# A change to a kernel

A Trainium2 kernel in raw Bass. Each change is traced through the code before it is run; then its result is given, and at the end why.

## The inputs

From the reference program:

~~~python
D_MODEL = 1024
BATCH = 1
SEQ = 256
DEPTH = 2
DEC_BATCH = 8
DEC_SEQ = 4
PAST_LEN = 1024
PAGE_SIZE = 128
HEAD_DIM = 64
ROT_DIM = HEAD_DIM // 4
ROPE_THETA = 500000.0
EPS = 1e-6
BLK = 128
NEG = -1e30
H_A = 8
Q_LORA = 384
KV_LORA = 256
NOPE_A = 64
ROPE_A = 32
V_A = 64
MLA_SCALE = (NOPE_A + ROPE_A) ** -0.5
H_B = 8
DIL_PATTERNS = ((128, 1), (512, 4), (2048, 16))
B_WINDOW = 2048
H_C = 16
KV_C = 4
C_WINDOW = 128
F_DENSE = 2816
N_EXPERTS = 8
TOP_K = 2
F_EXPERT = 3584
N_AB = (DEPTH + 1) // 2
N_C = DEPTH // 2
OFF_KV = Q_LORA
OFF_KR = Q_LORA + KV_LORA
OFF_B = Q_LORA + KV_LORA + ROPE_A
D_IN_AB = OFF_B + 3 * H_B * HEAD_DIM
D_CAT_AB = H_A * V_A + H_B * HEAD_DIM
D_QKV_C = (H_C + 2 * KV_C) * HEAD_DIM
kernel_name = 'hybrid_mla_dilated_swa_sink_moe_step'
F32 = jnp.float32
~~~

The reference program's inputs, by name, type and shape:

~~~text
x_prompt: float32 [1, 256, 1024]
x_sample: float32 [8, 4, 1024]
c_prompt: float32 [1, 1024]
c_sample: float32 [8, 1024]
cache_mla_ckv: float32 [1, 80, 128, 256]
cache_mla_krope: float32 [1, 80, 128, 32]
cache_b_k: float32 [1, 8, 1024, 8, 64]
cache_b_v: float32 [1, 8, 1024, 8, 64]
cache_c_k: float32 [1, 8, 128, 4, 64]
cache_c_v: float32 [1, 8, 128, 4, 64]
page_table: int32 [8, 8]
w_ada: float32 [2, 1024, 6144]
b_ada: float32 [2, 6144]
g_pre_mix: float32 [2, 1024]
g_post_mix: float32 [2, 1024]
g_pre_ffn: float32 [2, 1024]
g_post_ffn: float32 [2, 1024]
w_in_ab: float32 [1, 1024, 2208]
g_q_a: float32 [1, 384]
w_q_b: float32 [1, 384, 768]
g_kv_a: float32 [1, 256]
w_kv_b: float32 [1, 256, 8, 128]
w_out_ab: float32 [1, 1024, 1024]
w_ffd_in: float32 [1, 1024, 5632]
w_ffd_out: float32 [1, 2816, 1024]
w_qkv_c: float32 [1, 1024, 1536]
sinks_c: float32 [1, 16]
w_out_c: float32 [1, 1024, 1024]
w_router: float32 [1, 1024, 8]
b_router: float32 [1, 8]
w_moe_in: float32 [1, 8, 1024, 7168]
w_moe_out: float32 [1, 8, 3584, 1024]
~~~

## The kernel

This version passes the check below. Parts that the changes do not touch are left out, as marked.

~~~python
from contextlib import ExitStack
import numpy as np
import concourse.bass as bass
from concourse import mybir
F32 = mybir.dt.float32
I32 = mybir.dt.int32
U32 = mybir.dt.uint32
ALU = mybir.AluOpType
ACT = mybir.ActivationFunctionType
AX_X = mybir.AxisListType.X
D, P, KD = 1024, 128, 8
NTP, NB, TS = 256, 8, 4
NS = NB * TS
NT = NTP + NS
# ... lines 15 to 25 left out
MLA_SCALE = float(NOPE + RA) ** -0.5
HD_SCALE = float(HD) ** -0.5
# ... lines 28 to 43 left out
C_CM = C_RB + 3 * 32
C_EPS = C_CM + 128
NCST = C_EPS + 1
M_A, M_B, M_C, M_SB, M_NA, M_NB = 0, 384, 768, 1152, 1152 + BCOLS, 1152 + BCOLS + 256
NMSK = M_NB + 4 * 32
def shape_constants():
# ... lines 50 to 56 left out
    c[:, C_EPS] = EPS
    pos = [np.arange(128), 128 + np.arange(128), PAST + np.arange(128) % TS]
# ... lines 59 to 64 left out
    r = np.arange(64) % TS
# ... lines 66 to 79 left out
    t = (p % TS)[:, None]
    m[:, M_SB:M_SB + BCOLS] = count(PAST + t - keys[None])
    kb, kt = np.arange(NS)[None] // TS, np.arange(NS)[None] % TS
    for b in range(NB):
# ... lines 84 to 89 left out
GROUPS = ("B", "A", "B", "A")
# ... lines 91 to 95 left out
def ring_plan():
# ... lines 97 to 118 left out
    done = {k: n for n, k in enumerate((x[0], x[1]) for x in order + plan[-33:])}
    at, slot, before, arrived, total = {}, {}, {}, {}, [0] * NSLOT
    holds = [None] * NSLOT
    for n, (kind, j, dmas) in enumerate(plan):
        i = n if n < NSLOT else min(range(NSLOT), key=lambda i: done[holds[i]])
        before[n] = None if n < NSLOT else at[holds[i]]
# ... lines 125 to 138 left out
def build(nc, t_in, t_out):
    plan, at, slot, before, arrived = ring_plan()
# ... lines 141 to 148 left out
    with ctx:
        def sb(name, shape, dt=F32):
            return ctx.enter_context(nc.sbuf_tensor(name, shape, dt))
        def sem(name):
            return ctx.enter_context(nc.semaphore(name))
        big = sb("big", [P, NSLOT * SLOT + MIX])
        ring = big[:, 0:NSLOT * SLOT].rearrange("p (s n) -> p s n", s=NSLOT)
        mix = big[:, NSLOT * SLOT:NSLOT * SLOT + MIX]
        xT = sb("xT", [P, KD, NT])
        work = sb("work", [P, 3 * KD * NT])
        z = sb("z", [P, 6624])
# ... lines 160 to 165 stand in the diff
        gqkv = sb("gqkv", [P, QL + KV])
        vecT = sb("vecT", [P, 160])
        csT = sb("csT", [P, KD, CB])
        sinks = sb("sinks", [P, HC])
        nsinks = sb("nsinks", [P, HC])
        sinkr = sb("sinkr", [64, 1])
        nsinkr = sb("nsinkr", [64, 1])
        brout = sb("brout", [P, NE])
        wrout = sb("wrout", [P, KD, NE])
        ptab = sb("ptab", [1, NB * NPG], I32)
        nmax = sb("nmax", [P, 4, 2])
        lsum = sb("lsum", [P, 4, 4])
        rl = sb("rl", [P, 4, 2])
        ss = sb("ss", [P, 3, 6])
        hT = work[:, 0:2304].rearrange("p (k n) -> p k n", k=KD)
        fT = work[:, 2304:4608].rearrange("p (k n) -> p k n", k=KD)
        sq = work[:, 4608:6912].rearrange("p (k n) -> p k n", k=KD)
# ... lines 183 to 196 left out
        qls = z[:, 5664:6176].rearrange("p (c b n) -> p c b n", c=2, b=NB)
        qhs = z[:, 6176:6432].rearrange("p (b n) -> p b n", b=NB)
# ... lines 199 to 219 left out
        kcT_c = wukT.rearrange("p h c -> p (h c)").rearrange("p (b j n) -> p b j n", b=NB, j=2)
# ... lines 221 to 230 left out
        qbd0 = qbd.rearrange("p (j b n) -> p j b n", b=NB, j=4)
        qbd1 = qbd.rearrange("p (b j n) -> p b j n", b=NB, j=2)
# ... lines 233 to 247 left out
        rest_rows, rest_put = work[:, 1024:2048], tail[:, KD * CAP + NT:KD * CAP + 2 * NT]
        gpl = work[:, 2 * D:2 * D + 2]
        cnt_i = work[0:1, 2 * D + 8:2 * D + 16].bitcast(I32)
        htok = [work[:, 4608:4608 + D], work[:, 4608 + D:4608 + 2 * D], o_or_q[:, 0:D]]
        pick = o_or_q[:, D:D + 3 * PICK].rearrange("p (t n) -> p t n", t=3)
        E_BANK = ((0, 1, 2, 1), (3, 1, 2, 1))
        G_BANK = (0, 1, 2)
        logit = rt[:, 0:24].rearrange("p (t n) -> p t n", t=3)
        top = rt[:, 24:48].rearrange("p (t n) -> p t n", t=3)
        topi = rt[:, 48:72].bitcast(U32).rearrange("p (t n) -> p t n", t=3)
        topf = rt[:, 72:78].rearrange("p (t n) -> p t n", t=3)
        gate = rt[:, 84:96].rearrange("p (t n) -> p t n", t=3)
        oh = rt[:, 96:144].rearrange("p (w t n) -> p w t n", w=2, t=3)
        mask = rt[:, 144:168].rearrange("p (t n) -> p t n", t=3)
        gates = rt[:, 168:195].rearrange("p (n t) -> p n t", t=3)
# ... lines 263 to 269 left out
        ps = ctx.enter_context(nc.psum_tensor("ps", [P, 8 * 512], F32))
        def bank(i, n=512, at_=0, rows=P):
            return ps[0:rows, 512 * i + at_:512 * i + at_ + n]
        ident = cst[:, C_ID:C_ID + 128]
        ones = cst[:, C_ONE:C_ONE + 128]
        iota_c = cst[:, C_IC:C_IC + PICK]
# ... lines 276 to 281 left out
        sq_done, sq_added, stat_done, std_done = sem("squares_done"), sem("squares_added"), sem("sums_done"), sem("std_done")
        h_part, h_done, x_upd = sem("h_before_shift"), sem("h_done"), sem("x_updated")
# ... lines 284 to 301 left out
        y_tp, y_cp, s_out = sem("y_transposed"), sem("y_copied"), sem("stored")
        s_out0 = sem("stored_layer0")
        s_out1 = sem("stored_layer1")
        chain_v = sem("vector_chain")
# ... lines 306 to 310 left out
        e_t, e_tc = sem("e_act_turned"), sem("e_act_turned_copied")
        e_oeA, e_oeV, e_tp = sem("e_outT_copied_act"), sem("e_outT_copied_vec"), sem("e_out_tokens_ready")
        e_ocA, e_ocV = sem("e_out_copied_act"), sem("e_out_copied_vec")
        e_cb, e_add = sem("combine_done"), sem("combine_added")
# ... lines 315 to 320 stand in the diff
        s_mx, s_ex, s_rl = sem("group_max_done"), sem("group_exp_done"), sem("group_sum_inverted")
        s_tp, s_pcA, s_pcV = sem("group_probs_transposed"), sem("group_probsT_copied_act"), sem("group_probsT_copied_vec")
        s_pv, s_o, s_oc = sem("group_values_used"), sem("group_rows_done"), sem("group_rows_copied")
        s_ot, s_of = sem("group_rows_turned"), sem("group_out_copied")
# ... lines 325 to 352 left out
        def t_copies(engine, copy, act, t0, t1):
            for t in range(t0, t1):
# ... lines 355 to 375 left out
        unit_at = {unit: u for u, unit in enumerate(units)}
        used = []
        for kind, j, _n in plan:
            g = j // 3
            used.append({
# ... lines 381 to 383 left out
                "qkv_c": (z_done, 18 + 3 * j), "c_cache": (pv_done, unit_at["Cs", NB - 1] + 1), "out_c": (f_done, 20 + 4 * j),
# ... lines 385 to 390 left out
        def _(sp):
            sp.dma_start(xtok[:, 0:2, :], t_in["x_prompt"][0].rearrange("(t p) d -> p t d", p=P)).then_inc(s_xload, 16)
            sp.dma_start(cst[:, :], t_in["cst"][:, :]).then_inc(s_xload, 16)
            sp.dma_start(xtok[0:NS, 2, :], t_in["x_sample"].rearrange("b t d -> (b t) d")).then_inc(s_xload, 16)
# ... lines 395 to 397 left out
            for i, name in enumerate(("g_pre_mix", "g_post_mix", "g_pre_ffn", "g_post_ffn")):
# ... lines 399 to 517 left out
        def _(gp):
            nc.gpsimd.memset(wukT[64:128, :, :], 0.0).then_inc(w_zero, 1)
            gp.dma_start(ptab[:, :], t_in["page_table"].rearrange("b g -> (b g)").rearrange("(a n) -> a n", a=1)).then_inc(s_pt, 16)
            gp.dma_start(gqkv[:, 0:QL], t_in["g_q_a"].broadcast_to([P, QL])).then_inc(s_ld, 16)
            gp.dma_start(gqkv[:, QL:QL + KV], t_in["g_kv_a"].broadcast_to([P, KV])).then_inc(s_ld, 16)
            gp.dma_start(sinks[:, :], t_in["sinks_c"].broadcast_to([P, HC])).then_inc(s_ld, 16)
            gp.dma_start(brout[:, :], t_in["b_router"].broadcast_to([P, NE])).then_inc(s_ld, 16)
            with nc.allow_non_contiguous_dma(reason="64 single values"):
                gp.dma_start(sinkr[:, :], t_in["sinks_c"].rearrange("a (h o) -> h a o", o=1).broadcast_to([HC, TS, 1])).then_inc(s_ld, 16)
# ... lines 527 to 537 left out
            store(t_out["s_ckv"][:, :], z_ckv[0:NS, 2, :], s_out0)
            store(t_out["s_kr"][:, :], z_kr[0:NS, 2, 64:96], s_out0)
            store(t_out["s_bk"][:, :], z_qk[0:NS, 2, 512:1024], s_out0)
            store(t_out["s_bv"][:, :], z_v[0:NS, 2, :], s_out0)
# ... lines 542 to 557 left out
            store(t_out["s_ck"][:, :], z_c[0:NS, 2, 1024:1280], s_out1)
            store(t_out["s_cv"][:, :], z_c[0:NS, 2, 1280:1536], s_out1)
# ... lines 560 to 563 left out
            for kk in range(2):
                cols = slice(512 * kk, 512 * kk + 512)
                gp.wait_ge(y_cp, 3 * kk + 3)
                for t in range(2):
                    store(t_out["y_prompt"][128 * t:128 * t + 128, cols], htok[t][:, cols], s_out)
                store(t_out["y_sample"][:, cols], htok[2][0:NS, cols], s_out)
# ... lines 570 to 573 left out
        def _(pe):
            mm, tp = nc.tensor.matmul, nc.tensor.transpose
            def landed(kind, j):
                pe.wait_ge(s_in[slot_of(kind, j)], arrived[at[(kind, j)]])
# ... lines 578 to 589 stand in the diff
                        before_last()
                    for g in range(NT_ADA):
                        last = mm(ps[CB * g:CB * g + CB, 512 * b:512 * b + WA], csT[:, k, :], w[:, k, WA * g:WA * g + WA],
                                  start=(k == 0), stop=(k == KD - 1))
                last.then_inc(ada_done, 1)
            def ada_turn(b, rows):
                for m in range(WA // P):
                    last = tp(bank(b, CB * NT_ADA, CB * NT_ADA * m), rows[:, 128 * m:128 * m + 128],
                              ident[0:CB * NT_ADA, 0:CB * NT_ADA])
                last.then_inc(ada_tp, 1)
            def ada0():
                def can_turn(i, q, first):
                    pe.wait_ge(ada_row, 4 * i + (q + 1))
                    if q >= 2 or not first:
# ... lines 604 to 606 left out
                def round_(i, first):
                    for q in range(4):
                        pe.wait_ge(s_in[q], 16 * i + 16)
                        if q >= 2 or not first:
                            pe.wait_ge(ada_row, 4 * i + (q - 1))
                        w = ring[:, q, :].rearrange("p (k m) -> p k m", k=KD)
                        if first and q == 0:
                            ada_rows(w, 4)
                            continue
                        before = (i, q - 1, first) if q else (i - 1, 3, False)
# ... lines 617 to 636 left out
            for k in range(KD):
                if k >= 2:
                    pe.wait_ge(x_cp, k - 1)
                for t, (t0, n) in enumerate(TILES):
                    last = tp(bank(k % 2, n, t0), xtok[0:n, t, 128 * k:128 * k + 128], ident[0:n, 0:n])
                last.then_inc(x_tp, 1)
            pe.wait_ge(c_silu, 1)
            for k in range(KD):
                last = tp(bank(2, 9, 9 * k), cstok[:, 128 * k:128 * k + 128], ident[0:9, 0:9])
            pe.wait_ge(s_ldm, 5 * 16)
            tp(bank(3, 96), vecA, ident[0:96, 0:96])
            tp(bank(3, 64, 96), vecB, ident[0:64, 0:64]).then_inc(c_tp, 1)
            sums(0)
            pe.wait_ge(c_cp, 2)
            ada0()
            nt = 0
            def t_bank():
                if nt >= 4:
# ... lines 655 to 660 stand in the diff
                for q in range(4):
                    h, c = 2 * hp + q // 2, q % 2
                    last = tp(bank(b, 128, 128 * q, 64), kvb[:, c, 128 * h:128 * h + 64], ident)
                last.then_inc(t_done, 1)
                nt += 1
            def sample_rows(b, x, w, width, k, nk):
                for g, c0, c in pieces(width):
                    last = mm(piece(b, g, c), x, w[:, c0:c0 + c], start=(k == 0), stop=(k == nk - 1))
                return last
            nz = 0
            for j, w in enumerate((384, 288, 512, 512, 512)):
                landed("in_ab", j)
                wt = chunk("in_ab", j, 0, 8 * w).rearrange("p (k m) -> p k m", k=KD)
                for t, (t0, n) in enumerate(TILES):
                    if nz >= 4:
                        pe.wait_ge(z_cp, nz - 3)
                    for k in range(KD):
                        if nz == 0:
                            pe.wait_ge(h_done, k + 1)
                        if n < P:
                            last = sample_rows(nz % 4, hT[:, k, t0:t0 + n], wt[:, k, :], w, k, KD)
                        else:
                            last = mm(bank(nz % 4, w), hT[:, k, t0:t0 + n], wt[:, k, :], start=(k == 0), stop=(k == KD - 1))
                    last.then_inc(z_done, 1)
                    nz += 1
            def tp_tiles(src, m):
                nonlocal nt
                b = t_bank()
                for t, (t0, n) in enumerate(TILES):
                    last = tp(bank(b, n, t0, m), src(t, n), ident[0:n, 0:n])
# ... lines 691 to 710 left out
            for k in range(3):
                for g in range(4):
                    last = mm(piece(0, g, 192), qnT[:, k, NTP:NT], wt[:, k, 192 * g:192 * g + 192], start=(k == 0), stop=(k == 2))
# ... lines 714 to 733 left out
            def key_turn(s, i):
# ... lines 735 to 743 left out
                for f in range(FILLS[s]):
# ... lines 745 to 748 left out
                    if GROUPS[s] == "B":
                        off = 1024 * f + 512 * (i % 2) if i < 4 else 512 * f
                        for j in range(4):
                            last = tp(bank(bk, 128, 128 * j), chunk("bk", 3 * g + i // 2, off + 128 * j, 128), ident)
                    elif f < 2:
                        for q in range(4):
                            last = tp(bank(bk, 128, 128 * q), chunk("mla", 2 * g + i // 4, 1024 * (i % 4) + 512 * f + 128 * q, 128), ident)
                    else:
                        last = tp(bank(bk, 128), krb[:, 128 * i:128 * i + 128], ident)
# ... lines 758 to 793 left out
            def group_turn(s):
# ... lines 795 to 798 left out
                tp(bank(1, 128, 0, 32), s_scores[:, w:w + 32], ident).then_inc(s_tp, 1)
            def group_values(s, part):
# ... lines 801 to 816 left out
                if part:
                    v = z_v[0:NS, 2, :] if GROUPS[s] == "B" else z_ckv[0:NS, 2, :]
                    k0 = s_width(s)
                    mm(bank(0, w), pT[0:NS, k0:k0 + 128], v, start=False, stop=True, skip_group_check=True).then_inc(s_o, 1)
            def group_rows_turn(s):
                pe.wait_ge(s_oc, s + 1)
                for j in range(out_width(s) // 128):
                    last = tp(bank(1, 128, 128 * j), s_scores[:, 128 * j:128 * j + 128], ident)
                last.then_inc(s_ot, 1)
            def unit_scores(u):
# ... lines 827 to 831 left out
                if kind in ("Ap", "Bp", "Cp"):
                    for qt, (c0, nk) in enumerate(((0, 128), (128, 256))):
# ... lines 834 to 845 left out
                else:
                    keys = kcT_c[:, i, :, :]
                    for c0, n, kk, k0 in ((0, 128, keys, 0), (128, 32, kT1, NTP)):
                        for j in range(2):
                            last = mm(bank(score_bank(u), n, c0, 64), qbd1[:, i, j, :], kk[:, j, k0:k0 + n], start=(j == 0), stop=(j == 1))
                last.then_inc(sc_done, 1)
            def unit_transposes(u):
# ... lines 853 to 861 left out
                if n == 128:
                    for q in range(3):
                        last = tp(bank(b, 128, 128 * (q if q == 0 else 1 + (q - 1))), sc[:, 128 * q:128 * q + 128], ident)
                else:
                    nk = ktiles_of[kind]
                    for q in range(nk):
                        last = tp(bank(b, n, n * q), sc[0:n, 128 * q:128 * q + 128], ident[0:n, 0:n])
                    last = tp(bank(b, n, n * nk, 32), sc[0:n, 128 * nk:128 * nk + 32], ident[0:n, 0:n])
# ... lines 870 to 907 left out
            def late_rows(j, k0, k1):
                if k0 == 0:
                    landed("ada1", j)
                    if j % 3 == 0:
                        pe.wait_ge(ada_add, 12 + j)
                w = chunk("ada1", j, 0, 4096).rearrange("p (k m) -> p k m", k=KD)
                r0, c0 = 64 * (j % 3 // 2), 3072 + WA * (j % 3 % 2)
                for k in range(k0, k1):
                    for g in range(NT_ADA):
                        last = mm(ps[r0 + CB * g:r0 + CB * g + CB, c0:c0 + WA], csT[:, k, :], w[:, k, WA * g:WA * g + WA],
                                  start=(k == 0), stop=(k == KD - 1))
                if k1 == KD:
                    last.then_inc(ada_done, 1)
            def late_turns(j0):
                pe.wait_ge(ada_row, 12 + j0 + 3)
                for j in range(j0, j0 + 3):
                    i = j - j0
                    for m in range(WA // P):
                        last = tp(bank(6, 64, 128 * i + 64 * m), late_row[i][:, 128 * m:128 * m + 128], ident[0:64, 0:64])
                    last.then_inc(ada_tp, 1)
# ... lines 928 to 943 stand in the diff
                key_turn(0, 1)
                for s in range(4):
                    for i in range(KT_OF[s]):
                        if 1 <= i < KT_OF[s] - 1:
# ... lines 948 to 974 left out
            def attention1():
                kt_n = [NFILL // 2, NFILL // 2]
                landed("c_cache", 0)
                for b in range(NB):
                    par = b % 2
                    pe.wait_ge(kt_cp[par], kt_n[par])
                    for j in range(2):
                        last = tp(bank(7 - par, 128, 128 * j), chunk("c_cache", 0, 256 * b + 128 * j, 128), ident)
# ... lines 983 to 1027 left out
            for j in range(3):
                landed("qkv_c", j)
                wt = chunk("qkv_c", j, 0, 4096).rearrange("p (k m) -> p k m", k=KD)
                for t, (t0, n) in enumerate(TILES):
                    if nz >= 19:
                        pe.wait_ge(z_cp, nz - 3)
                    for k in range(KD):
                        if nz == 15:
                            pe.wait_ge(h_done, 16 + k + 1)
                        if n < P:
                            last = sample_rows(nz % 4, hT[:, k, t0:t0 + n], wt[:, k, :], 512, k, KD)
                        else:
                            last = mm(bank(nz % 4), hT[:, k, t0:t0 + n], wt[:, k, :], start=(k == 0), stop=(k == KD - 1))
# ... lines 1041 to 1045 left out
            mm(bank(7, 4), ident, ones[:, 0:4], start=True, stop=True).then_inc(e_o, 1)
# ... lines 1047 to 1053 left out
            pe.wait_ge(bd_rdy, 2)
            attention1()
            pe.wait_ge(pv_cp, NU)
            mm(bank(3, 4), ident, ones[:, 0:4], start=True, stop=True).then_inc(e_o, 4)
# ... lines 1058 to 1064 stand in the diff
                        pe.wait_ge(h_done, 24 + k + 1)
                    last = mm(bank(0, 8, 8 * t, n), hT[:, k, t0:t0 + n], wrout[:, k, :], start=(k == 0), stop=(k == KD - 1))
            last.then_inc(lg_done, 1)
            for t, (t0, n) in enumerate(TILES):
                for kk in range(2):
                    i = 2 * t + kk
                    if i >= 2:
                        pe.wait_ge(htok_cp, i - 1)
                    for k in range(4):
                        last = tp(bank(4 + i % 2, 128, 128 * k, n), hT[:, 4 * kk + k, t0:t0 + n], ident)
                    last.then_inc(htok_tp, 1)
            pe.wait_ge(msk_done, 1)
            for t in range(3):
                for tt in range(t + 1):
                    last = mm(bank(1, 8, 8 * t), cst[:, C_UP:C_UP + 128] if tt == t else ones, mask[:, tt, :],
                              start=(tt == 0), stop=(tt == t))
            for tt in range(3):
                last = mm(bank(1, 8, 24), ones, mask[:, tt, :], start=(tt == 0), stop=(tt == 2))
            last.then_inc(pos_done, 1)
            def gather(idx, tokens_ready=False):
                pe.wait_ge(e_pick, idx)
                for k in range(KD):
                    for t, (t0, n) in enumerate(TILES):
                        last = mm(bank(G_BANK[k // 3], CAP, CAP * (k % 3)), htok[t][:, 128 * k:128 * k + 128],
# ... lines 1089 to 1092 left out
            def turn_choice(it, cols):
                pe.wait_ge(e_add, NE * it + 2)
                for b, c0, c in ((5, 0, P), (6, P, EXTRA))[:-(-cols // P)] if cols else ((5, CAP, P),):
                    for t, (t0, n) in enumerate(TILES):
                        tp(bank(b, n, t0, c), pick[0:n, t, c0:c0 + c], ident[0:n, 0:n])
                    for t, (t0, n) in enumerate(TILES):
# ... lines 1099 to 1102 left out
            def act_turn(it, j):
# ... lines 1104 to 1106 left out
                for i in range(2):
                    last = tp(bank(4, 128, 128 * i), act_a[:, j, 128 * i:128 * i + 128], ident)
# ... lines 1109 to 1166 left out
            def wide_out(it, cols):
                pe.wait_ge(e_act, NFE * it + (NFE + 4))
                for q in range(FCH):
                    weights_in(it, 2 * FCH + q)
                    w = wslot(q).rearrange("p (f m) -> p f m", f=4)
                    for i in range(4):
                        act = act_b[:, q, i - 1, 0:cols] if i else act_a[:, q, 0:cols]
                        for k in range(KD):
                            last = mm(bank(5 + k // 3, cols, CAP * (k % 3)), w[:, i, 128 * k:128 * k + 128], act,
                                      start=(q == 0 and i == 0 and k % 3 == 0), stop=(q == FCH - 1 and i == 3),
                                      skip_group_check=True)
# ... lines 1178 to 1180 left out
            def out_transposes(it, cols):
                pe.wait_ge(e_oeA, it + 1)
                pe.wait_ge(e_oeV, it + 1)
                for k in range(KD):
                    last = tp(bank(5 + k // 4, 128, 128 * (k % 4)), oeT[:, k, 0:P], ident)
                for k in range(KD if cols > P else 0):
                    last = tp(bank(3 + k // 4, 128, 128 * (k % 4), EXTRA), oeT[:, k, P:CAP], ident)
                last.then_inc(e_tp, 1)
            def combine(it, cols):
                pe.wait_ge(e_ocA, it + 1)
                pe.wait_ge(e_ocV, it + 1)
                for i, k in enumerate((0, 4, 1, 5, 2, 6, 3, 7)):
# ... lines 1193 to 1238 left out
            with pe.If(npass > 1):
                with pe.Fori(1, npass) as p_:
                    pe.wait_ge(e_gcpA, 9 * p_)
                    pe.wait_ge(e_gcpV, 9 * p_)
                    gather(9 * p_ + 1)
# ... lines 1244 to 1249 stand in the diff
                    for k in range(4):
                        last = tp(bank(3 * kk + t, 128, 128 * k, n), xT[:, 4 * kk + k, t0:t0 + n], ident)
                    last.then_inc(y_tp, 1)
        @block.scalar
        def _(act):
            def fn(out, in_, f, **kw):
                return nc.scalar.activation(out, in_, f, **kw)
            def fn_copy(out, in_):
# ... lines 1258 to 1264 stand in the diff
                    fn(hT[:, k, 0:NTP], hT[:, k, 0:NTP], ACT.Identity, bias=mod[:, l, 24 * w + k, 0:1]).then_inc(h_done, 1)
            def f_out(L, n):
                for k in range(KD):
                    act.wait_ge(f_done, 8 * L + k + 1)
                    fn(sq[:, k, :], bank(4 + k % 2, NT), ACT.Square).then_inc(sq_done, 1)
                    fn(fT[:, k, :], bank(4 + k % 2, NT), ACT.Copy).then_inc(f_cp, 1)
                std(n)
            def x_squares(m):
                for k in range(KD):
                    act.wait_ge(x_upd, 8 * m + k + 1)
                    fn(sq[:, k, :], xT[:, k, :], ACT.Square).then_inc(sq_done, 1)
# ... lines 1276 to 1278 left out
            for k in range(KD):
                act.wait_ge(x_tp, k + 1)
                fn(sq[:, k, :], bank(k % 2, NT), ACT.Square).then_inc(sq_done, 1)
                fn(xT[:, k, :], bank(k % 2, NT), ACT.Copy).then_inc(x_cp, 1)
# ... lines 1283 to 1291 left out
            for j, w in enumerate((384, 288, 512, 512, 512)):
                for t, (t0, n) in enumerate(TILES):
# ... lines 1294 to 1325 left out
                if j < 2:
                    act.wait_ge(z_cp, nz)
                    for t, (t0, n) in enumerate(TILES):
                        last = fn(ss[0:n, t, 2 + j:3 + j], ss[0:n, t, j:j + 1], ACT.Sqrt, scale=1.0 / (QL, KV)[j],
                                  bias=cst[0:n, C_EPS:C_EPS + 1])
# ... lines 1331 to 1336 left out
            for g in range(4):
                last = fn(z2[0:NS, 2, 192 * g:192 * g + 192], piece(0, g, 192), ACT.Copy)
# ... lines 1339 to 1351 left out
            def group_exp(s):
                act.wait_ge(s_mx, s + 1)
                w = s_width(s) + 32
                fn(s_scores[:, 0:w], s_scores[:, 0:w], ACT.Exp, bias=nmax[:, 2, 0:1], accum_out=lsum[:, 2, 0:1]).then_inc(s_ex, 1)
# ... lines 1356 to 1360 left out
            def group_rows(s):
# ... lines 1362 to 1364 left out
                fn(s_scores[:, 0:w], bank(0, w), ACT.Copy, scale=rl[:, 2, 0:1]).then_inc(s_oc, 1)
# ... lines 1366 to 1494 left out
            for j in range(3):
                for t, (t0, n) in enumerate(TILES):
# ... lines 1497 to 1522 left out
            for t, (t0, n) in enumerate(TILES):
                for kk in range(2):
                    i = 2 * t + kk
                    act.wait_ge(htok_tp, i + 1)
                    fn(htok[t][0:n, 512 * kk:512 * kk + 512], bank(4 + i % 2, 512, 0, n), ACT.Copy).then_inc(htok_cp, 1)
# ... lines 1528 to 1533 left out
            def expert(it, p_):
                for j in range(FCH):
                    if j == 3:
                        act.wait_ge(e_ptp, it + 1)
                        for w, c in enumerate((P, EXTRA)):
# ... lines 1539 to 1541 left out
                    for i, b in enumerate(E_BANK[j % 2]):
# ... lines 1543 to 1551 left out
                fn(otok[0], bank(5), ACT.Copy, scale=gpl[:, 0:1])
                fn(otok[2][:, 0:512], bank(3, 512, 0, EXTRA), ACT.Copy, scale=gpl[0:EXTRA, 1:2]).then_inc(e_ocA, 1)
# ... lines 1554 to 1569 left out
            for k in range(KD):
                fn(sq[:, k, :], fT[:, k, :], ACT.Square).then_inc(sq_done, 1)
            std(7)
            for i in range(6):
                kk, t = i // 3, i % 3
                n = TILES[t][1]
                act.wait_ge(y_tp, i + 1)
                fn(htok[t][0:n, 512 * kk:512 * kk + 512], bank(i, 512, 0, n), ACT.Copy).then_inc(y_cp, 1)
        @block.vector
        def _(dve):
            V = nc.vector
            nv = [0]
            def link(ins):
                nv[0] += 1
                ins.then_inc(chain_v, 1)
                dve.wait_ge(chain_v, nv[0])
            def sample(t, k0=0, k1=KD):
                return t[:, k0:k1, NTP:NT].rearrange("p k (b t) -> p k b t", t=TS)
            def per_batch(t):
                return t[:, :, 1:9].unsqueeze(3).broadcast_to([P, KD, NB, TS])
            def pre_norm(n, l, w):
                sh = mod[:, l, 24 * w:24 * w + 8, :]
                if n:
                    dve.wait_ge(x_upd, 4 * n)
                else:
# ... lines 1595 to 1608 stand in the diff
                dve.wait_ge(sq_done, 8 * n + k + 1)
                ins = V.tensor_tensor(sq[:, 0, :], sq[:, 0, :], sq[:, k, :], ALU.add)
                if k < KD - 1:
                    link(ins)
                else:
                    ins.then_inc(sq_added, 1)
            def post_norm(n, m, w):
                g = coef[:, 2 * w + 1, :, :]
                for k in range(KD):
# ... lines 1618 to 1621 left out
                    add_square(n, k)
                    V.tensor_scalar(fT[:, k, 0:NTP], fT[:, k, 0:NTP], g[:, k, 0:1], None, ALU.mult)
                    last = V.tensor_tensor(fT[:, k, NTP:NT].rearrange("p (b t) -> p b t", t=TS),
                                           fT[:, k, NTP:NT].rearrange("p (b t) -> p b t", t=TS),
# ... lines 1626 to 1636 stand in the diff
                        scaled(k + 1)
                    dve.wait_ge(chain_v, base + k + 1)
                    V.tensor_tensor(xT[:, k, :], xT[:, k, :], fT[:, k, :], ALU.add).then_inc(x_upd, 1)
            def ada_bias(l, m0, m):
                return vecT[:, 48 * l + m0:48 * l + m0 + m].unsqueeze(2).broadcast_to([P, m, 9])
            def coefficients(l, w0=0, w1=2):
                for w in range(w0, w1):
                    for i, (name, blk) in enumerate((("pre", 8), ("post", 16))):
                        g = vecT[:, 96 + 32 * w + 16 * i + 8 * l:96 + 32 * w + 16 * i + 8 * l + 8].unsqueeze(2).broadcast_to([P, 8, 9])
                        src = mod[:, l, 24 * w + blk:24 * w + blk + 8, :]
                        if name == "pre":
                            V.scalar_tensor_tensor(out=coef[:, 2 * w, :, :], in0=src, scalar=1.0, in1=g, op0=ALU.add, op1=ALU.mult)
                        else:
                            last = V.tensor_tensor(coef[:, 2 * w + 1, :, :], src, g, ALU.mult)
                link(last)
            def rope(x, n, heads, half, tab, ta, tb, done=None, value=0):
                c = tab[0:n, 0:2 * half].unsqueeze(1).broadcast_to([n, heads, 2 * half])
                s1 = tab[0:n, 2 * half:3 * half].unsqueeze(1).broadcast_to([n, heads, half])
                s2 = tab[0:n, 3 * half:4 * half].unsqueeze(1).broadcast_to([n, heads, half])
                V.tensor_tensor(ta, x[:, :, 0:2 * half], c, ALU.mult)
                V.tensor_tensor(tb[:, :, 0:half], x[:, :, half:2 * half], s1, ALU.mult)
                link(V.tensor_tensor(tb[:, :, half:2 * half], x[:, :, 0:half], s2, ALU.mult))
                last = V.tensor_tensor(x[:, :, 0:2 * half], ta, tb, ALU.add)
                if done is None:
                    link(last)
# ... lines 1662 to 1677 left out
            link(V.tensor_copy(vecT[:, :], bank(3, 160)))
            V.memset(z_kr[:, :, 0:64], 0.0)
            link(V.memset(qbd, 0.0))
            with dve.Fori(0, 3) as i:
                for q in range(4):
                    dve.wait_ge(ada_tp, 4 * i + (q + 1))
                    V.tensor_tensor(by_tile(mod[:, 0, bass.ds(16 * i + 4 * q, 4), :]), turned(6 + q % 2),
                                    by_tile(vecT[:, bass.ds(16 * i + 4 * q, 4)].unsqueeze(2).broadcast_to([P, 4, 9])),
                                    ALU.add).then_inc(ada_add, 1)
            dve.wait_ge(s_ld, 8 * 16)
            V.tensor_scalar(nsinks[:, :], sinks[:, :], -1.0, None, ALU.mult)
            link(V.tensor_scalar(nsinkr[:, :], sinkr[:, :], -1.0, None, ALU.mult))
# ... lines 1690 to 1692 left out
            for j, (zz, width, g0) in enumerate(((z_qa, QL, 0), (z_ckv, KV, QL))):
                dve.wait_ge(qn_rdy, j + 1)
                for t, (t0, n) in enumerate(TILES):
                    last = V.reciprocal(ss[0:n, t, 4 + j:5 + j], ss[0:n, t, 2 + j:3 + j])
                link(last)
                if j == 1:
                    for t, (t0, n) in enumerate(TILES):
                        kr = z_kr[0:n, t:t + 1, 64:96]
                        ta, tb = rope_tmp(rtmp2[:, 640:960], n, 1, 32)
                        rope(kr, n, 1, 16, cst[:, C_RA + 64 * t:C_RA + 64 * t + 64], ta, tb)
                for t, (t0, n) in enumerate(TILES):
                    last = V.scalar_tensor_tensor(out=zz[0:n, t, :], in0=zz[0:n, t, :], scalar=ss[0:n, t, 4 + j:5 + j],
                                                  in1=gqkv[0:n, g0:g0 + width], op0=ALU.mult, op1=ALU.mult)
# ... lines 1706 to 1708 left out
            for t, (t0, n) in enumerate(TILES):
                ta, tb = rope_tmp(rtmp2, n, 16, 16)
                rope(z_qk[0:n, t, :].rearrange("p (h d) -> p h d", h=16), n, 16, 8, cst[:, C_RB + 32 * t:C_RB + 32 * t + 32], ta, tb, z_rdy, 3 + t)
            for t, (t0, n) in enumerate(TILES):
                dve.wait_ge(q_cp, min(2 * t + 2, 5))
                ta, tb = rope_tmp(rtmp2, n, 8, 32)
                rope(z2[0:n, t, :].rearrange("p (h d) -> p h d", h=8)[:, :, 64:96], n, 8, 16,
                     cst[:, C_RA + 64 * t:C_RA + 64 * t + 64], ta, tb, q_rope, t + 1)
            t_copies(dve, V.tensor_copy, False, T_QK, T_QK + 8)
            copied(dve, T_QK + 7)
            for j in range(4):
                for r in range(2):
                    h = 2 * j + r
                    last = V.tensor_copy(qbd0[64 * r:64 * r + 64, j, :, 4 * h:4 * h + 4],
                                         qT0[64 * r:64 * r + 64, j, NTP:NT].rearrange("p (b t) -> p b t", t=TS))
# ... lines 1724 to 1727 left out
            for c in range(2):
                V.tensor_copy(qls[:, c, :, :].rearrange("p b (h t) -> p h b t", t=TS),
                              qlT[:, c, :, NTP:NT].rearrange("p h (b t) -> p h b t", t=TS))
            V.tensor_copy(qhs[64:96, :, :].rearrange("p b (h t) -> p h b t", t=TS),
                          qhT[64:96, :, NTP:NT].rearrange("p h (b t) -> p h b t", t=TS))
            for b in range(NB):
                r = 32 * (b % 4)
                last = V.tensor_copy(qbdr[r:r + 32, b // 4, r:r + 32].rearrange("p (h t) -> p h t", t=TS),
                                     qhT[64:96, :, NTP + TS * b:NTP + TS * b + TS])
# ... lines 1737 to 1749 left out
            def group_new(s):
# ... lines 1751 to 1754 left out
                scale, m0 = (MLA_SCALE, M_NB) if GROUPS[s] == "A" else (HD_SCALE, M_NB + 64)
                V.scalar_tensor_tensor(out=s_scores[:, w:w + 32], in0=bank(2, 32, 384), scalar=scale,
                                       in1=msk[:, m0 + 32 * g:m0 + 32 * g + 32], op0=ALU.mult, op1=ALU.add).then_inc(s_ncp, 1)
# ... lines 1758 to 1771 left out
            def group_sum(s):
                dve.wait_ge(s_ex, s + 1)
                V.reciprocal(rl[:, 2, 0:1], lsum[:, 2, 0:1]).then_inc(s_rl, 1)
# ... lines 1775 to 1778 left out
            def unit_max(u):
# ... lines 1780 to 1787 left out
                scale = MLA_SCALE if kind[0] == "A" else HD_SCALE
# ... lines 1789 to 1813 left out
            def unit_probs(u):
# ... lines 1815 to 1823 left out
                if nh == 2:
                    V.tensor_scalar(sc[:, 0:128], sc[:, 0:128], r[:, 0:1], None, ALU.mult)
                    V.tensor_scalar(sc[:, 128:384], sc[:, 128:384], r[:, 1:2], None, ALU.mult).then_inc(pr_done, 1)
                else:
                    w = 128 * ktiles_of[kind] + 32
                    V.tensor_scalar(sc[0:n, 0:w], sc[0:n, 0:w], r[0:n, 0:1], None, ALU.mult).then_inc(pr_done, 1)
# ... lines 1830 to 1882 left out
            for f in range(NFD):
# ... lines 1884 to 1889 left out
                V.tensor_tensor(actd[:, f, :], bank(2 * (f % 2) + 1, NT), silu_d, ALU.mult).then_inc(act_done, 1)
# ... lines 1891 to 1983 left out
            def expert(it, e, p_, base):
# ... lines 1985 to 1987 left out
                for j in range(FCH):
# ... lines 1989 to 1992 left out
                    for i, b in enumerate(E_BANK[j % 2]):
# ... lines 1994 to 1996 left out
                        V.tensor_tensor(out, bank(b, w, 256), sil[i % 2][:, 0:w], ALU.mult).then_inc(e_act, 1)
# ... lines 1998 to 2003 left out
                V.tensor_scalar(otok[2][:, 512:1024], bank(4, 512, 0, EXTRA), gpl[0:EXTRA, 1:2], None, ALU.mult).then_inc(e_ocV, 1)
                gather_copy(it + p_ + 2)
                for i, k in enumerate((0, 4, 1, 5, 2, 6, 3, 7)):
                    dve.wait_ge(e_cb, NE * it + (i + 1))
                    V.tensor_tensor(fT[:, k, :], bank((5, 6, 7)[i % 3], NT), fT[:, k, :], ALU.add).then_inc(e_add, 1)
# ... lines 2009 to 2046 left out
def kernel(**inputs):
# ... lines 2048 to 2051 left out
    cst, msk = shape_constants()
# ... lines 2053 to 2061 left out
~~~

## The check

Each version is built for the chip and then run in the instruction-level simulator with its race detector on. The run must end, and the outputs must be finite and agree with the reference within bounds. A version can fail by a data race, a semaphore race, a deadlock, NaN or inf, wrong values, a read of memory that it has not written, or a refusal by the build. The simulator fills memory that was never written with NaN and refuses most reads of bytes that still belong to an earlier tile. The race detector takes semaphore waits and drains, with what follows from them, as order. Queue order serves between TensorE's matmuls and transposes, except in the row-tile case below; on another engine it does not order a compute instruction's write after an earlier compute instruction's read, whatever the distance. It also counts as data races, when nothing orders them, two engines on one PSUM bank and 32-partition quadrant, reads included; two matmuls from different row tiles of one tiling mode into one bank and quadrant; and two Pool instructions in which different Q7 cores both read or both write the same 16 partitions, the cores being counted from each operand's start partition. A wait on an engine's compute instruction covers its earlier compute instructions. Most reads of SBUF or PSUM bytes last written under another tensor's name are refused, padding included.

## Change 1, to the kernel above

~~~diff
--- before.py
+++ after.py
@@ -160,6 +160,7 @@
         o_or_q = sb("o_or_q", [P, KD * NT])
         rinv_rstd = sb("rinv_rstd", [P, 2 * NT])
         rinv, rstd = rinv_rstd[:, 0:NT], rinv_rstd[:, NT:2 * NT]
+        rcol = sb("rcol", [P, 2, 3])
         mod = sb("mod", [P, 2, 48, 9])
         coef = sb("coef", [P, 4, KD, 9])
         cst = sb("cst", [P, NCST])
@@ -315,6 +316,7 @@
         e_pick, e_gat, e_gcpA, e_gcpV = sem("pick_ready"), sem("gathered"), sem("gather_copied_act"), sem("gather_copied_vec")
         e_ptp, e_pcp = sem("put_transposed"), sem("put_copied")
         chain_e = sem("vector_chain_experts")
+        rc_rdy, rb_rdy = sem("inverse_root_by_token"), sem("inverse_root_spread")
         rest_zero = sem("rest_rows_cleared")
         k_used, s_kr = sem("key_tile_used"), sem("rope_keys_loaded")
         s_new, s_ncp = sem("new_token_scores_done"), sem("new_token_scores_copied")
@@ -578,12 +580,22 @@
             def sums(n):
                 if n % 2 or n == 0:
                     pe.wait_ge(sq_added, (n + 1) // 2 + 1)
-                    mm(bank(7, NT), ones, sq[:, 0, :], start=True, stop=True).then_inc(stat_done, 1)
+                    token_sums(0, 0, 0).then_inc(stat_done, 1)
                     return
                 for k in range(KD):
                     pe.wait_ge(sq_done, 8 * n + k + 1)
-                    last = mm(bank(7, NT), ones, sq[:, k, :], start=(k == 0), stop=(k == KD - 1))
+                    last = token_sums(k, 0, KD - 1)
                 last.then_inc(stat_done, 1)
+            def token_sums(k, first, end):
+                for t, t0 in enumerate((0, 128, 160)):
+                    last = mm(bank(7, 1, t), sq[:, k, t0:t0 + P], ones[:, 0:1], start=(k == first and t == 0), stop=(k == end),
+                              skip_group_check=True)
+                return last
+            def spread(n):
+                pe.wait_ge(rc_rdy, n + 1)
+                for t, t0 in enumerate((0, 128, 160)):
+                    last = mm(bank(2, P, t0), rcol[:, 1, t:t + 1].broadcast_to([P, P]), ident, start=True, stop=True)
+                last.then_inc(rb_rdy, 1)
             def ada_rows(w, b, before_last=None):
                 for k in range(KD):
                     if k == KD - 1 and before_last:
@@ -655,6 +667,7 @@
                     copied(pe, nt - 4)
                 return 4 + nt % 4
             pe.wait_ge(s_ld, 8 * 16)
+            spread(0)
             pe.wait_ge(ada_add, 12)
             for hp in range(4):
                 b = t_bank()
@@ -928,16 +941,20 @@
             def sums_and_late(n, j0):
                 late_rows(j0, 0, 3)
                 sums(n)
-                late_rows(j0, 3, KD)
+                late_rows(j0, 3, 5)
+                spread(n)
+                late_rows(j0, 5, KD)
                 late_rows(j0 + 1, 0, 4)
                 for k in range(KD):
                     pe.wait_ge(sq_done, 8 * (n + 1) + k + 1)
-                    last = mm(bank(7, NT), ones, sq[:, k, :], start=(k == 0), stop=(k == KD - 1))
+                    last = token_sums(k, 0, KD - 1)
                     if k == KD - 1:
                         last.then_inc(stat_done, 1)
                     elif k % 2 == 0:
                         late_rows(j0 + 1, 4 + k // 2, 5 + k // 2)
-                late_rows(j0 + 2, 0, KD)
+                late_rows(j0 + 2, 0, 2)
+                spread(n + 1)
+                late_rows(j0 + 2, 2, KD)
             def attention0():
                 new_scores(0)
                 key_turn(0, 0)
@@ -1058,7 +1075,9 @@
             linear_out(2, "out_c", 4, KD, oT)
             mm(bank(3, 4), ident, ones[:, 0:4], start=True, stop=True).then_inc(e_o, 2)
             sums(5)
+            spread(5)
             sums(6)
+            spread(6)
             for t, (t0, n) in enumerate(TILES):
                 for k in range(KD):
                     if t == 0:
@@ -1244,6 +1263,7 @@
                     pass_body(NE * p_, p_)
             pe.wait_ge(e_add, 64 * npass + 2)
             sums(7)
+            spread(7)
             for kk in range(2):
                 pe.wait_ge(x_upd, 24 + 4 * kk + 4)
                 for t, (t0, n) in enumerate(TILES):
@@ -1258,7 +1278,7 @@
                 return fn(out, in_, ACT.Copy)
             def std(n):
                 act.wait_ge(stat_done, n + 1)
-                fn(rstd[:, :], bank(7, NT), ACT.Sqrt, scale=1.0 / D, bias=cst[:, C_EPS:C_EPS + 1]).then_inc(std_done, 1)
+                fn(rcol[:, 0, :], bank(7, 3), ACT.Sqrt, scale=1.0 / D, bias=cst[:, C_EPS:C_EPS + 1]).then_inc(std_done, 1)
             def add_shift(n, l, w):
                 for k in range(KD):
                     act.wait_ge(h_part, 9 * n + k + 2)
@@ -1595,14 +1615,15 @@
                     dve.wait_ge(x_cp, KD)
                 link(V.tensor_tensor(sample(hT), sample(xT), per_batch(coef[:, 2 * w, :, :]), ALU.mult))
                 dve.wait_ge(std_done, n + 1)
-                link(V.reciprocal(rinv[:, :], rstd[:, :]))
+                V.reciprocal(rcol[:, 1, :], rcol[:, 0, :]).then_inc(rc_rdy, 1)
+                dve.wait_ge(rb_rdy, n + 1)
                 link(V.tensor_tensor(sample(hT), sample(hT), sample_rinv(), ALU.mult))
                 V.tensor_tensor(sample(hT), sample(hT), per_batch(sh), ALU.add).then_inc(h_part, 1)
                 for k in range(KD):
                     V.scalar_tensor_tensor(out=hT[:, k, 0:NTP], in0=xT[:, k, 0:NTP], scalar=coef[:, 2 * w, k, 0:1],
-                                           in1=rinv[:, 0:NTP], op0=ALU.mult, op1=ALU.mult).then_inc(h_part, 1)
+                                           in1=bank(2, NTP), op0=ALU.mult, op1=ALU.mult).then_inc(h_part, 1)
             def sample_rinv():
-                return rinv[:, NTP:NT].rearrange("p (b t) -> p b t", t=TS).unsqueeze(1).broadcast_to([P, KD, NB, TS])
+                return bank(2, NS, NTP).rearrange("p (b t) -> p b t", t=TS).unsqueeze(1).broadcast_to([P, KD, NB, TS])
             def add_square(n, k):
                 if k == 0:
                     return
@@ -1626,11 +1647,12 @@
                                            g[:, k, 1:9].unsqueeze(2).broadcast_to([P, NB, TS]), ALU.mult)
                 link(last)
                 dve.wait_ge(std_done, n + 1)
-                link(V.reciprocal(rinv[:, :], rstd[:, :]))
+                V.reciprocal(rcol[:, 1, :], rcol[:, 0, :]).then_inc(rc_rdy, 1)
+                dve.wait_ge(rb_rdy, n + 1)
                 base = nv[0]
                 def scaled(k):
                     nv[0] += 1
-                    V.tensor_tensor(fT[:, k, :], fT[:, k, :], rinv[:, :], ALU.mult).then_inc(chain_v, 1)
+                    V.tensor_tensor(fT[:, k, :], fT[:, k, :], bank(2, NT), ALU.mult).then_inc(chain_v, 1)
                 scaled(0)
                 for k in range(KD):
                     if k + 1 < KD:
~~~

### Trace

**Step 1. The diff, hunk by hunk.**
- Hunk 1 adds SBUF `rcol`, [128, 2, 3] fp32, 24 bytes per partition.
- Hunk 2 adds semaphores `rc_rdy` and `rb_rdy`.
- Hunk 3: `sums` uses `token_sums` (bank 7, columns 0 to 2); `spread` writes bank 2, columns 0 to 287.
- Hunk 4 puts `spread(0)` after `ada0()`.
- Hunk 5 puts `spread(n)` and `spread(n + 1)` inside `sums_and_late`.
- Hunk 6 adds `spread(5)` and `spread(6)`; hunk 7 adds `spread(7)` before the output transposes.
- Hunk 8: `std` writes `rcol[:, 0, :]` from `bank(7, 3)`.
- Hunk 9: `pre_norm` inverts into `rcol[:, 1, :]`, waits on `rb_rdy`, and reads bank 2 in place of `rinv`.
- Hunk 10: `post_norm` does the same; `scaled(k)` reads `bank(2, NT)`.

**Step 2. Shapes and arithmetic of `token_sums`.** The stationary operand is `sq[:, k, t0:t0 + P]`, [128 features, 128 tokens]; the moving one is `ones[:, 0:1]`. The output is [128 tokens, 1] at column t. Starts 0, 128 and 160 cover 0..127, 128..255 and 160..287, so the last ends exactly at NT = 288. `std` then reads three fully written columns.

**Step 3. Do the accumulate bits survive three columns in one bank?** Only `k == first and t == 0` has `start`. The Trainium skill's PSUM page says such a matmul clears the bits of the whole bank in the quadrants written, and a later matmul without it overwrites where the bit is clear. At k = 0, t = 1 and 2 overwrite; at k = 1..7 all three add; at k = 7 they finish. The interleaved `late_rows` writes bank 6, so it clears nothing in bank 7. This holds.

**Step 4. `spread`.** out[m, n] = sum over p of rcol[p, 1, t] * ident[p, n] = rcol[n, 1, t], so each partition receives the token row. Every matmul has `start=True`; clearing leaves data in place, so columns 0..159 keep their values, while 160..255 are rewritten with the same tokens. All of 0..287 is written before `rb_rdy` rises. The new Vector operands have one PSUM input each, beside SBUF inputs, which is legal.

**Step 5. Reuse of `rcol` and bank 7.** Could ACT overwrite `rcol[:, 0, :]` for n + 1 before DVE read it for n? After a post norm, ACT's `x_squares` waits for `x_upd`, issued after that reciprocal. After a pre norm, `add_shift` waits for `h_part`, also later than the reciprocal. Could DVE overwrite `rcol[:, 1, :]` under PE's read? `dve.wait_ge(rb_rdy, n + 1)` stands between. In the even rounds `sq_done` comes from ACT after its earlier `std`, so bank 7 is read before it is rewritten there; in the odd rounds `sq_added` follows DVE's waits on `sq_done`.

**Step 6. Do the waits close a circle?** `spread(n)` waits `rc_rdy >= n + 1`. That needs `std_done`, which needs `stat_done`, and each `sums(n)` stands earlier on PE. For n = 0, DVE's loop needs `ada_tp` up to 12, all issued in `ada0()` ahead of `spread(0)`. In `sums_and_late`, `spread(n)` comes before the squares of n + 1, and those need the `x_upd` that it releases. The calls of `sums_and_late` and ACT's order of late-row copies are left out, so those places stay uninspected. No printed line forms a cycle.

**Step 7. Is bank 2 free when each `spread` writes it?** `rc_rdy` is incremented by a DVE instruction that follows `wait_ge(std_done, n + 1)`. It therefore covers every earlier DVE instruction and every ACT instruction up to `std(n)`. Earlier readers of bank 2 on those engines are finished. Bank 2 between two consecutive spreads is covered the same way: `post_norm` waits `chain_v` to `base + 8` before its last add, after all eight `scaled` reads.

**Step 8. Is bank 2 still being read when PE next writes it after a pre norm?** For n = 0, `z` tile nz = 2 uses bank 2. It follows nz = 0, whose k loop ends at `h_done` 8. ACT gives the eighth after `h_part >= 9*0 + 7 + 2 = 9`, which is the last of the nine DVE instructions reading bank 2. That order is closed. The router after n = 6 takes banks 0, 1, 4 and 5, and likewise waits for the eighth `h_done` on its first tile.

**Step 9. The same question after the last post norm, n = 7.** PE runs:
`sums(7)`, `spread(7)`, then `pe.wait_ge(x_upd, 24 + 4 * kk + 4)` and `tp(bank(3 * kk + t, 128, 128 * k, n), xT[...], ident)`.
With kk = 0 the wait is for 28. The earlier three post norms gave 24, so 28 means that the adds for k = 0..3 are done. The banks are 0, 1 and 2, and t = 2 writes **bank 2**, rows 0:32, columns 0..511.

DVE runs `scaled(0)`; then for each k: `scaled(k + 1)`, a wait on `chain_v` for `base + k + 1`, then the add with `x_upd`. When the k = 3 add raises `x_upd` to 28, the reads issued so far are `scaled(0)` to `scaled(4)`. Still to come are `scaled(5)`, `scaled(6)` and `scaled(7)`, each reading `bank(2, NT)` on all 128 partitions.

**Step 10. Does anything hold PE back?** Between the wait for 28 and the t = 2 transposes stand only the transposes into banks 0 and 1. The wait for 32 belongs to kk = 1, which writes banks 3, 4 and 5. No semaphore orders `scaled(5..7)` before the bank 2 writes. Before the change `scaled` read SBUF `rinv`, so an early start at 28 touched nothing that DVE still needed. Now TensorE writes quadrant 0 of bank 2 while VectorE reads it, and the transposed x replaces the inverse roots in columns 0..287 of partitions 0..31. The PSUM page counts two engines on one bank and quadrant as a collision, and the bytes themselves overlap.

**Step 11. Weighing.** Layout, accumulation bits and the `rcol` handshake hold in the printed lines. The unordered pair in step 9 does not depend on any left-out line, and a detector that goes by ordering meets it on every schedule. Wrong values in y on partitions 0..31 could follow, but the race is reported as the cause. The forecast is a data race in the final output stage: PE's transposes into bank 2 against DVE's `scaled(5)` to `scaled(7)`.

Verdict before the run: it fails with a data race (chance of passing: 4 in 100).

### Result

The version failed with a data race.

~~~text
PsumBankConflict: PSUM bank conflict (core 0): PE WRITE(ps) and the earlier DVE READ(ps) both use PSUM bank 2, partitions 0-31, and nothing orders them: the earlier instruction is DVE instruction #1253 and engine PE is only synchronized with DVE instructions through #1250.
Prior Instruction I-28828 : DVE TensorTensor out=[dt.float32@work_set+4032:[[6912, 128], [1, 288]]] in=[dt.float32@work_set+4032:[[6912, 128], [1, 288]], dt.float32@ps_set+1024:[[4096, 128], [1, 288]]] op=AluOpType.mult  update:S[vector_chain]++1
Current Instruction I-24091 :  PE Matmult out=[dt.float32@ps_set+1024:[[4096, 32], [1, 128]]] in=[dt.float32@cst_set:[[1081, 128], [1, 128]], dt.float32@xT_set+256:[[2304, 128], [1, 32]]] start_tensor_calc=True stop_tensor_calc=True is_transpose=True tile_size=(128, 32) tile_position=(0, 0) 
~~~

## Trying a fix

Step 9 found it: PE's 32-row transpose into bank 2 is ordered only through DVE #1250, the add for k = 3; by printed order #1253 is `scaled(6)`. Both output sides must leave bank 2 for bank 6, which `rc_rdy` proves drained, keeping the early start.

~~~diff
--- before.py
+++ after.py
@@ -1269,5 +1269,5 @@
                 for t, (t0, n) in enumerate(TILES):
                     for k in range(4):
-                        last = tp(bank(3 * kk + t, 128, 128 * k, n), xT[:, 4 * kk + k, t0:t0 + n], ident)
+                        last = tp(bank((0, 1, 6, 3, 4, 5)[3 * kk + t], 128, 128 * k, n), xT[:, 4 * kk + k, t0:t0 + n], ident)
                     last.then_inc(y_tp, 1)
         @block.scalar
@@ -1595,5 +1595,5 @@
                 n = TILES[t][1]
                 act.wait_ge(y_tp, i + 1)
-                fn(htok[t][0:n, 512 * kk:512 * kk + 512], bank(i, 512, 0, n), ACT.Copy).then_inc(y_cp, 1)
+                fn(htok[t][0:n, 512 * kk:512 * kk + 512], bank((0, 1, 6, 3, 4, 5)[i], 512, 0, n), ACT.Copy).then_inc(y_cp, 1)
         @block.vector
         def _(dve):
~~~

No output transpose writes bank 2 any more. `spread(7)` waits for `rc_rdy`, which follows DVE's earlier reads and, through `std_done`, those of ACT, so bank 6 has no open reader. Both sides index the same tuple, and no semaphore count changes. The remaining risk is a value error in the new sums that the race hid; the traced shapes and bits make that unlikely. Chance of passing: 91 in 100.

The patched version passed the check.

The run confirms that the conflict in bank 2 is gone and shows no other fault; the patched version was not run on a chip. The patch cures the fault and gives up neither the early start at 28 nor any part of the change. Both edits were run together. "Both output sides must leave bank 2 for bank 6" is too strong: bank 7 would also do, since `std(7)` has read it before `rc_rdy`.

## Why change 1 failed

The rule is that of the check, and of the Trainium skill's PSUM page: TensorE writing and VectorE reading one bank and quadrant must be ordered, since together they raise an error and the read mostly returns wrong data. Before the change the inverse roots lay in SBUF `rinv`, so the wait for 28 needed to protect only the `xT` blocks being transposed. A chip would likely be harmed (not run).

The trace in hindsight. The forecast was right, by steps 9 and 10: the message names one of the three reads that the trace listed as pending. A phrase of step 11 is false, "Wrong values in y on partitions 0..31": the partitions of `fT` are features, and the final transposes turn them into columns, so the harm would fall in y columns 128k to 128k + 31 for k = 5 to 7. Step 6 leaves the callers of `sums_and_late` uninspected, as it says. The patched version's run settles that doubt for the simulator only.

To carry over. When a value moves from SBUF into a PSUM bank, check every later access by another engine to that bank and quadrant against the last read of the value: an early-release wait such as `x_upd` at 28 of 32 that was safe before may now come before the remaining reads.
